# A change to a kernel

A Trainium2 kernel in Tile. Each change is traced through the code before it is run; then its result is given, and at the end why.

## The inputs

From the reference program:

~~~python
D_MODEL = 1024
BATCH = 1
SEQ = 512
DEPTH = 2
DEC_BATCH = 8
DEC_SEQ = 4
PAST_LEN = 256
PAGE_SIZE = 128
ATT_HEADS = 8
ATT_HEAD_DIM = 64
ATT_WIDTH = ATT_HEADS * ATT_HEAD_DIM
MOBA_BLOCK = 256
MOBA_TOPK = 3
MOBA_Q_CHUNK = 32
CONV_CH = 512
CONV_GROUPS = 8
CONV_LEN = 31
HGRN_HEADS = 8
HGRN_DK = 128
HGRN_DV = 128
HGRN_KEY_WIDTH = HGRN_HEADS * HGRN_DK
HGRN_VAL_WIDTH = HGRN_HEADS * HGRN_DV
HGRN_CHUNK = 64
EPS = 1e-6
AB_SPLITS = [ATT_WIDTH] * 4 + [CONV_CH] * 3
C_SPLITS = [HGRN_KEY_WIDTH, HGRN_KEY_WIDTH, HGRN_VAL_WIDTH, HGRN_VAL_WIDTH]
kernel_name = 'moba_conformer_hgrn2_hybrid_step'
_drawn_inputs = setup_inputs
def setup_inputs(seed: int = 0) -> dict:
    key = jax.random.key(seed)
    ks = jax.random.split(key, 24)
    n_pages = PAST_LEN // PAGE_SIZE
    n_used = DEC_BATCH * n_pages
    n_pool = n_used + n_used // 4
    def nrm(k, shape, s):
        return s * jax.random.normal(k, shape, jnp.float32)
    page_table = jax.random.permutation(ks[6], n_pool)[:n_used].reshape(DEC_BATCH, n_pages).astype(jnp.int32)
    return {
        'x_prompt': nrm(ks[0], (BATCH, SEQ, D_MODEL), 1.0),
        'x_sample': nrm(ks[1], (DEC_BATCH, DEC_SEQ, D_MODEL), 1.0),
        'cache_k': nrm(ks[2], (n_pool, PAGE_SIZE, ATT_HEADS, ATT_HEAD_DIM), 1.0),
        'cache_v': nrm(ks[3], (n_pool, PAGE_SIZE, ATT_HEADS, ATT_HEAD_DIM), 1.0),
        'state_conv': nrm(ks[4], (DEC_BATCH, CONV_LEN - 1, CONV_CH), 0.5),
        'state_hgrn': nrm(ks[5], (DEC_BATCH, HGRN_HEADS, HGRN_DK, HGRN_DV), 0.3),
        'page_table': page_table,
        'norm_0': 1.0 + nrm(ks[7], (D_MODEL,), 0.02),
        'w_in_0': nrm(ks[8], (D_MODEL, sum(AB_SPLITS)), D_MODEL ** -0.5),
        'q_norm_0': 1.0 + nrm(ks[9], (ATT_HEAD_DIM,), 0.02),
        'k_norm_0': 1.0 + nrm(ks[10], (ATT_HEAD_DIM,), 0.02),
        'conv_w_0': nrm(ks[11], (CONV_LEN, CONV_CH), CONV_LEN ** -0.5),
        'conv_b_0': nrm(ks[12], (CONV_CH,), 0.01),
        'conv_ln_g_0': 1.0 + nrm(ks[13], (CONV_CH,), 0.02),
        'conv_ln_b_0': nrm(ks[14], (CONV_CH,), 0.01),
        'w_out_0': nrm(ks[15], (ATT_WIDTH + CONV_CH, D_MODEL), (ATT_WIDTH + CONV_CH) ** -0.5),
        'norm_1': 1.0 + nrm(ks[16], (D_MODEL,), 0.02),
        'w_in_1': nrm(ks[17], (D_MODEL, sum(C_SPLITS)), D_MODEL ** -0.5),
        'lb_logits': nrm(ks[18], (DEPTH, HGRN_KEY_WIDTH), 0.5),
        'o_norm_1': 1.0 + nrm(ks[19], (HGRN_DV,), 0.02),
        'w_out_1': nrm(ks[20], (HGRN_VAL_WIDTH, D_MODEL), HGRN_VAL_WIDTH ** -0.5),
    }
def setup_inputs(seed=0):
    import zlib
    import numpy as np
    out = dict(_drawn_inputs(seed))
    spreads = {}
    factors = {'norm_0': 2.705,
     'q_norm_0': 8.0,
     'conv_b_0': 8.0,
     'conv_ln_g_0': 8.0,
     'conv_ln_b_0': 39.627,
     'o_norm_1': 39.623}
    for name, (base, spread) in spreads.items():
        noise = np.random.default_rng([zlib.crc32(name.encode()), seed]).standard_normal(out[name].shape)
        drawn = base * np.exp(spread * noise) if base else spread * noise
        out[name] = __import__('jax').numpy.asarray(drawn.astype(out[name].dtype))
    for name, factor in factors.items():
        out[name] = (out[name] * factor).astype(out[name].dtype)
    return out
~~~

## The kernel

This version passes the check below. Parts that the changes do not touch are left out, as marked.

~~~python
from contextlib import ExitStack
import numpy as np
import concourse.bass as bass
import concourse.tile as tile
from concourse import mybir
from concourse._compat import with_exitstack
F32 = mybir.dt.float32
F32R = mybir.dt.float32r
BF16 = mybir.dt.bfloat16
I32 = mybir.dt.int32
AF = mybir.ActivationFunctionType
ALU = mybir.AluOpType
AX = mybir.AxisListType
D = 1024
KT = 8
TP = 512
TS = 32
T = TP + TS
HALF = T // 2
NS = 8
NEG = -1.0e30
EPS = 1e-6
C_ID = 0
C_BLK = 128
C_CAUS = 256
C_SM = 384
C_EXP = 448
C_SEL = 456
C_SEL2 = 472
C_END = 600
# ... lines 31 to 43 left out
    for lag in range(4):
        lv[:, 32 * lag:32 * lag + 32] = t - s == lag
    for lag in range(1, 4):
# ... lines 47 to 52 left out
PARAMS = (("n0", 8), ("n1", 8), ("cb", 4), ("lg", 4), ("lb", 4), ("on", 1), ("lo", 16), ("qg", 1), ("cw", 124))
NPAR = sum(n for _, n in PARAMS)
@with_exitstack
def hybrid_step(ctx, tc, xt_in, cache_kt, cache_v, conv_in, hgrn_in, page_table, par_in, k_norm_0,
# ... lines 57 to 59 left out
    V, A, G, PE, SP = nc.vector, nc.scalar, nc.gpsimd, nc.tensor, nc.sync
    cp = ctx.enter_context(tc.tile_pool(name="cp", bufs=1))
    wp = ctx.enter_context(tc.tile_pool(name="wp", bufs=3))
    hp = ctx.enter_context(tc.tile_pool(name="hp", bufs=1))
    pp = ctx.enter_context(tc.tile_pool(name="pp", bufs=1, space=bass.MemoryType.PSUM))
    cnt = [0]
    def nm(s):
        cnt[0] += 1
        return f"{s}{cnt[0]}"
    def mk(pool, tag, shape, bufs, dt=F32):
        return pool.tile(shape, dt, name=nm(tag), tag=tag, bufs=bufs)
    def bank(tag, cols=512, dt=F32):
        return pp.tile([128, cols], dt, name=nm(tag), tag=tag, bufs={"g": 3, "s": 2, "t": 2, "o": 1}[tag])
    cst = cp.tile([128, C_END], F32, name="cst")
    ident = cst[:, C_ID:C_ID + 128]
    blk = cst[:, C_BLK:C_BLK + 128]
    eps = cp.tile([128, 1], F32, name="eps")
    ones = cp.tile([128, 128], F32, name="ones")
# ... lines 78 to 83 left out
    def transpose(out, in_, np_):
        PE.transpose(out, in_, ident[:np_, :np_])
    def split(hi, lo, src, eng=None):
        A.activation(hi, src, AF.Copy)
        (eng or V).tensor_tensor(lo, src, hi, op=ALU.subtract)
    def rsqrt(y, v, r, scale, eng):
        eng.tensor_scalar(v, v, scale, EPS, op0=ALU.mult, op1=ALU.add)
        eng.tensor_scalar(y.bitcast(I32), v.bitcast(I32), -0.5, float(0x5F375A86), op0=ALU.mult, op1=ALU.add)
        for _ in range(3):
            eng.tensor_tensor(r, y, y, op=ALU.mult)
            if eng is V:
                V.scalar_tensor_tensor(r, r, -0.5, v, op0=ALU.mult, op1=ALU.mult)
                V.scalar_tensor_tensor(y, r, 1.5, y, op0=ALU.add, op1=ALU.mult)
            else:
                eng.tensor_tensor(r, r, v, op=ALU.mult)
                eng.tensor_scalar(r, r, -0.5, 1.5, op0=ALU.mult, op1=ALU.add)
                eng.tensor_tensor(y, y, r, op=ALU.mult)
    HC = (slice(0, HALF), slice(HALF, T))
    TOK = [(i, 128 if i < 4 else TS, slice(i * 128, min(T, i * 128 + 128))) for i in range(5)]
    def halves(tl):
        return [[t[:, HC[hf]] for t in tl] for hf in range(2)]
    def wtile(w, col, k0=0, k1=KT):
        nk = k1 - k0
        raw = mk(wp, "wr", [128, nk, 128], 3)
        SP.dma_start(raw, w[col // 128, :, k0:k1, :])
        wh = mk(wp, "wh", [128, nk, 128], 3, F32R)
        wl = mk(wp, "wl", [128, nk, 128], 3, F32R)
        A.activation(wh, raw, AF.Copy)
        V.tensor_tensor(wl, raw, wh, op=ALU.subtract)
        return wh, wl, k0, k1
    def unit(w, a, hf):
        ps = bank("g", HALF)
        wh, wl, k0, k1 = w
        for k in range(k0, k1):
            ah, al = a[0][hf][k], a[1][hf][k]
            PE.matmul(ps, wh[:, k - k0, :], ah, start=(k == k0), stop=False)
            PE.matmul(ps, wh[:, k - k0, :], al, start=False, stop=False)
            PE.matmul(ps, wl[:, k - k0, :], ah, start=False, stop=(k == k1 - 1))
        return ps
    vecs = cp.tile([128, NPAR], F32, name="vecs")
    gk_bc = cp.tile([128, 64], F32, name="gk_bc")
    r1b = cp.tile([128, HALF], F32, name="r1b")
    pt = cp.tile([1, 16], I32, name="pt")
    gq8 = cp.tile([128, 1], F32, name="gq8")
    vidx, r0 = {}, 0
    for name, n in PARAMS:
        vidx[name] = r0
        r0 += n
    def vec(name, k=0):
        return vecs[:, vidx[name] + k:vidx[name] + k + 1]
    xTall = hp.tile([128, KT, T], F32, name="xTall")
    xT = [xTall[:, k, :] for k in range(KT)]
    hh_ = [mk(hp, "h", [128, T], 2 * KT, F32R) for _ in range(2 * KT)]
    def normed(pool, g, rb, hf):
        for k in range(KT):
            tmp = mk(pool, "tb", [128, HALF], 3)
            V.scalar_tensor_tensor(tmp, xT[k][:, HC[hf]], vec(g, k), rb, op0=ALU.mult, op1=ALU.mult)
            split(hh_[k][:, HC[hf]], hh_[KT + k][:, HC[hf]], tmp)
    h = (halves(hh_[:KT]), halves(hh_[KT:]))
    m_ = {}
    def mtile(key, dt=F32R):
        m_[key] = mk(hp, "m", [128, T], 2 * KT, dt)
        return m_[key]
    with tc.tile_pool(name="l0", bufs=1) as lp:
        def sqa(q, x):
            A.activation(q, x, AF.Square)
        def sqv(q, x):
            V.tensor_tensor(q, x, x, op=ALU.mult)
        def sqg(q, x):
            G.tensor_tensor(q, x, x, op=ALU.mult)
        def xga(k, hs):
            A.activation(xg[k][:, hs], xT[k][:, hs], AF.Copy, scale=vec("n0", k))
        def xgv(k, hs):
            V.tensor_scalar(xg[k][:, hs], xT[k][:, hs], vec("n0", k), None, op0=ALU.mult)
        SQ = (sqg, sqa, sqa, sqv)
        SQB = (sqg, sqa, sqa, sqv)
        XG = (xga, xgv, xga, xgv, xga, xgv, xga, xgv, )
        NM = (V, V, V, V, V, V, V, V, )
# ... lines 162 to 164 left out
        def rdma(i, j):
            SP.dma_start(raws[i][:, 4 * j:4 * j + 4, :], w_in_0[(2560, 2048)[i] // 128, :, 4 * j:4 * j + 4, :])
        def xdma(hf, i):
            SP.dma_start(xTall[:, 2 * i:2 * i + 2, HC[hf]], xt_in[:, 2 * i:2 * i + 2, HC[hf]])
# ... lines 169 to 179 left out
        SP.dma_start(gk_bc, bass.AP(tensor=k_norm_0.tensor, offset=k_norm_0.offset, ap=[[0, 128], [1, 64]]))
# ... lines 181 to 183 left out
        for _ in range(9):
            PE.matmul(warm, ones, ones, start=True, stop=True)
        def unit0(i, hf):
            ps = bank("g", HALF)
            for k in range(KT):
                PE.matmul(ps, raws[i][:, k, :], xg[k][:, HC[hf]], start=(k == 0), stop=(k == KT - 1))
            return ps
        def scaled(ps, hf, u):
            e = mk(lp, "rs" if u else "ct", [128, HALF], 2)
            V.tensor_tensor(e, ps, rbc[hf], op=ALU.mult)
            return e
        def unit_n(w, hf, u):
            ps = unit(w, h, hf)
            return scaled(ps, 1, u) if hf else ps
        def unit_to(out, w, hf):
            ps = unit(w, h, hf)
            if hf:
                V.tensor_tensor(out[:, HC[1]], ps, r1b, op=ALU.mult)
            else:
                A.activation(out[:, HC[0]], ps, AF.Copy)
        def norms(hf):
            pb = bank("t", HALF)
            for i in range(2):
                PE.matmul(pb, ones, sqs[hf][:, i, :], start=(i == 0), stop=(i == 1))
            A.activation(rbc[hf], pb, AF.Sqrt, scale=1.0 / D, bias=eps)
            V.reciprocal(rbc[hf], rbc[hf])
# ... lines 210 to 222 left out
        def rawsplit():
            for k in range(KT):
                A.activation(hh_[k][:, HC[1]], xT[k][:, HC[1]], AF.Copy, scale=vec("n0", k))
                V.scalar_tensor_tensor(hh_[KT + k][:, HC[1]], xT[k][:, HC[1]], vec("n0", k), hh_[k][:, HC[1]],
                                       op0=ALU.mult, op1=ALU.subtract)
        def wsplits():
            for raw in raws:
                wh = mk(wp, "wh", [128, KT, 128], 3, F32R)
                wl = mk(wp, "wl", [128, KT, 128], 3, F32R)
                A.activation(wh, raw, AF.Copy)
                V.tensor_tensor(wl, raw, wh, op=ALU.subtract)
                ws0.append((wh, wl, 0, KT))
        def norm_a():
            for k in range(KT):
                tmp = mk(lp, "tb", [128, HALF], 3)
                NM[k].tensor_tensor(tmp, xg[k][:, HC[0]], rbc[0], op=ALU.mult)
                split(hh_[k][:, HC[0]], hh_[KT + k][:, HC[0]], tmp)
# ... lines 240 to 259 left out
        identb = lp.tile([128, 128], BF16, name="identb")
        G.tensor_copy(identb, ident)
        causb = lp.tile([128, 128], BF16, name="causb")
        G.tensor_copy(causb, cst[:, C_CAUS:C_CAUS + 128])
        smb = lp.tile([128, 64], BF16, name="smb")
        G.tensor_copy(smb, cst[:, C_SM:C_SM + 64])
        qbd = lp.tile([128, 4, NS, 32], F32, name="qbd")
        G.memset(qbd, 0.0)
        ksT = lp.tile([128, 4, TS], F32, name="ksT")
        vsn = lp.tile([TS, 512], F32, name="vsn")
        gas = lp.tile([128, 4, TS], F32, name="gas")
        cw = vecs[:, vidx["cw"]:vidx["cw"] + 124]
        A.activation(cw, cw, AF.Copy, scale=0.5)
        cw = cw.rearrange("p (a b) -> p a b", a=4)
        cvs = ExitStack()
        vp = cvs.enter_context(tc.tile_pool(name="cv", bufs=1))
        us = vp.tile([128, 4, NS, 34], F32, name="us")
# ... lines 277 to 282 left out
        def ugate(pb):
            tb = mk(lp, "tb", [128, HALF], 3)
            A.activation(tb, pb, AF.Tanh, scale=0.5)
            return tb
        def uval(c, hf, tb, pa):
            m = HALF if hf == 0 else TP - HALF
            V.scalar_tensor_tensor(up[c][:, 30 + hf * HALF:30 + hf * HALF + m], tb[:, :m], 1.0, pa[:, :m],
                                   op0=ALU.add, op1=ALU.mult)
            if hf:
                V.scalar_tensor_tensor(us[:, c, :, 30:34], tb[:, m:].rearrange("p (n t) -> p n t", t=4), 1.0,
                                       pa[:, m:].rearrange("p (n t) -> p n t", t=4), op0=ALU.add, op1=ALU.mult)
        def uconv(c):
            pr = mk(vp, "pg0", [128, NS, 4, 31], 1)
            uv = us[:, c]
            win = bass.AP(tensor=uv.tensor, offset=uv.offset, ap=[list(uv.ap[0]), [34, NS], [1, 4], [1, 31]])
            V.tensor_tensor(pr, win, cw[:, c, :].unsqueeze(1).unsqueeze(1).to_broadcast([128, NS, 4, 31]), op=ALU.mult)
            V.reduce_sum(cy[c][:, TP:T], pr.rearrange("p n t j -> p (n t) j"), axis=AX.X)
            V.tensor_scalar(cy[c][:, TP:T], cy[c][:, TP:T], vec("cb", c), None, op0=ALU.add)
            V.tensor_scalar(cy[c][:, :TP], up[c][:, 0:TP], cw[:, c, 0:1], vec("cb", c), op0=ALU.mult, op1=ALU.add)
# ... lines 302 to 314 left out
        kz = [lp.tile([128, 2, TP], F32, name=f"kz{b}") for b in range(2)]
# ... lines 316 to 400 left out
        def attend(c, rq, qT, kT, vt, ga):
            po = bank("o")
            for i in range(4):
                L = 128 * (i + 1)
# ... lines 405 to 410 left out
                for hh in range(2):
# ... lines 412 to 416 left out
                    P = mk(qp, "PP", [128, 512], 3)
# ... lines 418 to 423 left out
                    PT = mk(qp, "PT", [128, 512], 3)
# ... lines 425 to 435 left out
        cu = vp.tile([128, 4, 30], F32, name="cu")
        cs = vp.tile([128, 4, NS, 30], F32, name="cs", tag="pg0")
# ... lines 438 to 443 left out
        qp = aes.enter_context(tc.tile_pool(name="qk", bufs=1))
        p0 = prep(0)
# ... lines 446 to 505 left out
        for g in range(2):
            s = bank("s", 288)
            ss_.append(s)
            for j in range(2):
                kns = []
                for n4 in range(4):
# ... lines 512 to 514 left out
                    SP.dma_start(knT, cache_kt[bass.ds(rg, 1)].rearrange("a p c t -> (a p) (c t)"))
                    kns.append(knT)
                for c in range(4):
                    for n4 in range(4):
                        PE.matmul(s[32 * n4:32 * n4 + 32, j * 128:(j + 1) * 128], qbd[:, c, 4 * g + n4, :],
                                  kns[n4][:, c * 128:(c + 1) * 128], start=(c == 0), stop=(c == 3),
                                  tile_position=(0, 32 * n4))
            PE.matmul(s[:, 256:288], identb, smb[:, 32 * g:32 * g + 32], start=True, stop=False)
            for c in range(4):
                for n4 in range(4):
                    PE.matmul(s[32 * n4:32 * n4 + 32, 256:288], qbd[:, c, 4 * g + n4, :], ksT[:, c, :],
                              start=False, stop=(c == 3), tile_position=(0, 32 * n4))
        for g in range(2):
            s = ss_[g]
            mx = mk(lp, "mx", [128, 4], 4)
            V.tensor_reduce(mx[:, 0:1], s, axis=AX.X, op=ALU.max, negate=True)
            P = mk(lp, "P", [128, 512], 2)
            A.activation(P[:, :288], s, AF.Exp, bias=mx[:, 0:1], accum_out=mx[:, 1:2])
            V.reciprocal(mx[:, 2:3], mx[:, 1:2])
            V.tensor_scalar_mul(P[:, :288], P[:, :288], mx[:, 2:3])
# ... lines 535 to 538 left out
            PT = mk(qp, "PT", [128, 512], 3)
            A.activation(PT[:, :256], pT[:, :256], AF.Copy)
            A.activation(PT[:32, 256:384], pT[:32, 256:384], AF.Copy)
            PTs.append(PT)
        oms = []
        for g in range(2):
            PT = PTs[g]
            ov = bank("s")
            PE.matmul(ov, PT[:32, 256:384], vsn, start=True, stop=False)
            for j in range(2):
                for n4 in range(4):
                    n = 4 * g + n4
                    vv = mk(lp, "kn", [128, T], 8)[:, :512]
                    rg = SP.value_load(pt[0:1, 2 * n + j:2 * n + j + 1], min_val=0, max_val=cache_v.shape[0] - 1)
                    SP.dma_start(vv, cache_v[bass.ds(rg, 1)].rearrange("a p h d -> (a p) (h d)"))
                    PE.matmul(ov[32 * n4:32 * n4 + 32, :], PT[:, 128 * j + 32 * n4:128 * j + 32 * n4 + 32], vv,
                              start=False, stop=(j == 1), tile_position=(0, 32 * n4))
            om = mk(lp, "P", [128, 512], 2)
            V.tensor_tensor(om.rearrange("p (h d) -> p h d", d=64), ov.rearrange("p (h d) -> p h d", d=64),
                            exm.unsqueeze(2).to_broadcast([128, 8, 64]), op=ALU.mult)
            oms.append(om)
        os_ps = bank("o", 128).rearrange("p (c t) -> p c t", c=4)
        for g in range(2):
            for c in range(4):
                PE.matmul(os_ps[:, c, 16 * g:16 * g + 16], oms[g][:, c * 128:(c + 1) * 128], sel, start=True, stop=True)
        oTs = lp.tile([128, 4, TS], F32, name="oTs")
        V.tensor_tensor(oTs, os_ps, gas, op=ALU.mult)
        for c in range(4):
            split(m_["h", c][:, TP:T], m_["l", c][:, TP:T], oTs[:, c])
        m = (halves([m_["h", k] for k in range(KT)]), halves([m_["l", k] for k in range(KT)]))
        r1s = [mk(lp, "rs", [128, HALF], 2), r1b]
        for hf in range(2):
            sacc = mk(lp, "tb", [128, HALF], 3)
            for c in range(KT):
                ps = unit(wtile(w_out_0, c * 128), m, hf)
                V.tensor_tensor(xT[c][:, HC[hf]], ps, xT[c][:, HC[hf]], op=ALU.add)
                if hf:
                    A.activation(hh_[c][:, HC[1]], xT[c][:, HC[1]], AF.Copy, scale=vec("n1", c))
                    V.scalar_tensor_tensor(hh_[KT + c][:, HC[1]], xT[c][:, HC[1]], vec("n1", c), hh_[c][:, HC[1]],
                                           op0=ALU.mult, op1=ALU.subtract)
                if c == 0:
                    A.activation(sacc, xT[c][:, HC[hf]], AF.Square)
                else:
                    sq = mk(lp, "ct", [128, HALF], 2)
                    A.activation(sq, xT[c][:, HC[hf]], AF.Square)
                    V.tensor_tensor(sacc, sacc, sq, op=ALU.add)
            pr_ = bank("t", HALF)
            PE.matmul(pr_, ones, sacc, start=True, stop=True)
            A.activation(r1s[hf], pr_, AF.Sqrt, scale=1.0 / D, bias=eps)
            V.reciprocal(r1s[hf], r1s[hf])
            if hf == 0:
                normed(lp, "n1", r1s[0], 0)
        aes.close()
    with tc.tile_pool(name="l1", bufs=1) as lp:
        lvt = lp.tile([128, 224], F32, name="lvt")
        SP.dma_start(lvt, lv_in)
        lvm = lvt.bitcast(I32)
        lbm = lp.tile([128, 6, 8], F32, name="lbm")
        l0 = vecs[:, vidx["lo"]:vidx["lo"] + 8]
        l1 = vecs[:, vidx["lo"] + 8:vidx["lo"] + 16]
# ... lines 599 to 610 left out
        for b in range(2):
            ad = lp.tile([128, 4, 32], F32, name=f"AD{b}")
            at = lp.tile([128, 4, 128], F32, name=f"AT{b}")
            as_ = lp.tile([128, 128], F32, name=f"AS{b}")
            vs = lp.tile([128, 128], F32, name=f"VS{b}")
            VS.append(vs)
            qs = lp.tile([128, 2, TS], F32, name=f"QS{b}")
            QS.append(qs)
            for t in (ad, at, as_, qs, vs):
                G.memset(t, 0.0)
            ADs.append(ad)
            AT.append(at)
            ADx.append(as_)
        oh = [mtile(("oh", k)) for k in range(KT)]
        ol = [mtile(("ol", k)) for k in range(KT)]
        def rep4(out, src, los, n, raw=None):
            r4 = mk(lp, "r4", [128, 4, TS], 2)
            G.tensor_copy(r4, src[:, TP:T].unsqueeze(1).to_broadcast([128, 4, TS]))
            pv = bank("t", 128)
            transpose(pv, r4.rearrange("p a t -> p (a t)"), 128)
            if raw is not None:
                V.tensor_copy(raw[:TS], pv[:TS])
            A.activation(out, pv, AF.Copy)
            for l in los:
                V.tensor_tensor(out[l:l + n], pv[l:l + n], out[l:l + n], op=ALU.subtract)
        def proj(hd):
            f, kk, qq = mk(lp, "f", [128, T], 2), mk(lp, "kk", [128, T], 2), mk(lp, "qq", [128, TP], 2)
            gg, vT = mk(lp, "gg", [128, T], 2), mk(lp, "vT", [128, T], 2)
            def ep_f(ps, hs):
                A.activation(f[:, hs], ps, AF.Sigmoid)
            qx = mk(lp, "qx", [128, T // 32, 80], 1)
            def ep_q(ps, hs):
                sg = mk(lp, "sg", [128, HALF], 4)
                A.activation(sg, ps, AF.Sigmoid)
                o = hs.start
                for a, b in ((0, 256), (256, 272)) if o == 0 else ((0, 16), (16, 272)):
                    n = max(1, (b - a) // 32)
                    t0 = (o + a) % 32
                    i0 = (o + a) // 32
                    V.tensor_tensor(qx[:, i0:i0 + n, t0:t0 + (b - a) // n], sg[:, a:b].rearrange("p (n t) -> p n t", n=n),
                                    ps[:, a:b].rearrange("p (n t) -> p n t", n=n), op=ALU.mult)
            def ep_g(ps, hs):
                sg = mk(lp, "sg", [128, HALF], 4)
                A.activation(sg, ps, AF.Sigmoid)
                V.tensor_tensor(gg[:, hs], sg, ps, op=ALU.mult)
            def ep_v(ps, hs):
                A.activation(vT[:, hs], ps, AF.Copy)
            jobs = ((1024, ep_f), (0, ep_q), (2048, ep_v), (3072, ep_g))
            for grp in (jobs[:2], jobs[2:]):
                ws = [wtile(w_in_1, col + hd * 128) for col, _ in grp]
                for hf in range(2):
                    for w, (_, ep) in zip(ws, grp):
                        ps = unit(w, h, hf)
                        if hd == 0 and hf:
                            raw = mk(lp, "sg", [128, HALF], 4)
                            V.tensor_tensor(raw, ps, r1b, op=ALU.mult)
                            ps = raw
                        ep(ps, HC[hf])
            if hd == 0:
                normed(lp, "n1", r1b, 1)
            V.tensor_scalar(f, f, lbm[:, 5, hd:hd + 1], lbm[:, 4, hd:hd + 1], op0=ALU.mult, op1=ALU.add)
            G.tensor_scalar(kk, f, -1.0, 1.0, op0=ALU.mult, op1=ALU.add)
            vt = mk(lp, "vt", [128, 512], 2)
            pv = bank("t")
            for i in range(4):
                transpose(pv[:, i * 128:(i + 1) * 128], vT[:, i * 128:(i + 1) * 128], 128)
            A.activation(vt, pv, AF.Copy)
            vs = VS[hd % 2]
            vx = mk(lp, "vx", [128, 128], 2, F32R)
            rep4(vx, vT, (32, 96), 32, vs)
            return f, kk, qx, qq, vt, vs, vx, gg
        def scan(hd, f, kk, qx, qq, vt, vs, vx, gg):
            b = hd % 2
            ad, at, as_, qs = ADs[b], AT[b], ADx[b], QS[b]
            def lag(x, l):
                return x[:, :, (0, 32, 56, 72)[l]:(32, 56, 72, 80)[l]].rearrange("p n (g t) -> p n g t", t=4 - l)
            f4 = f.rearrange("p (n g t) -> p n g t", g=8, t=4)
            for l in range(1, 4):
                V.tensor_tensor(lag(qx, l), lag(qx, l - 1)[:, :, :, 1:], f4[:, :, :, 1:5 - l], op=ALU.mult)
            qy = mk(lp, "qy", [128, T // 32, 56], 1)
            q4 = qy[:, :, 0:32].rearrange("p n (g t) -> p n g t", t=4)
            for l in range(4):
                V.tensor_tensor(q4[:, :, :, l], lag(qx, l)[:, :, :, 0], f4[:, :, :, 0], op=ALU.mult)
            pl = bank("s", 400)
            for c in range(4):
                for j in range(4):
                    t0 = c * 128 + j * 32
                    PE.matmul(pl[32 * j:32 * j + 32, c * 80:c * 80 + 80], kk[:, t0:t0 + 32], qx[:, t0 // 32],
                              start=True, stop=True, tile_position=(0, 32 * j))
            PE.matmul(pl[0:32, 320:400], kk[:, TP:T], qx[:, TP // 32], start=True, stop=True, tile_position=(0, 0))
            for l in range(4):
                m = lvm[:, 32 * l:32 * l + 32].rearrange("p (g t) -> p g t", t=4)[:, :, l:]
                V.copy_predicated(ad.rearrange("p c (g t) -> p c g t", t=4)[:, :, :, l:],
                                  m.unsqueeze(1).to_broadcast([128, 4, 8, 4 - l]),
                                  lag(pl[:, :320].rearrange("p (c x) -> p c x", c=4), l))
                V.copy_predicated(as_[:TS, :TS].rearrange("p (n g t) -> p n g t", n=1, t=4)[:, :, :, l:], m[:32].unsqueeze(1),
                                  lag(pl[:32, 320:400].unsqueeze(1), l))
            for b2 in range(2):
                A.activation(qs[:, b2].rearrange("p (j u t) -> p j u t", u=2, t=4)[:, :, b2],
                             qy[:, TP // 32, 0:32].rearrange("p (j u t) -> p j u t", u=2, t=4)[:, :, b2], AF.Copy)
            tot, hsz, tots = f, 1, None
            def blk_lag(x, l):
                a, b = ((0, 32), (32, 48), (48, 56))[l - 1]
                x = x[:, :, a:b].rearrange("p n (h x) -> p n h x", h=2)
                return x[:, :, :, 4:16] if l == 1 else x
            def quads(kk, tot):
                t4 = tot[:, :TP // 4].rearrange("p (n h j) -> p n h j", h=2, j=4)
                def by(l, j, n):
                    return t4[:, :, :, j:j + n].unsqueeze(4).to_broadcast([128, 16, 2, n, 4])
                q = qy[:, :16]
                for l in (2, 3):
                    n = 4 - l
                    V.tensor_tensor(blk_lag(q, l).rearrange("p n h (j t) -> p n h j t", t=4),
                                    blk_lag(q, l - 1)[:, :, :, 4:].rearrange("p n h (j t) -> p n h j t", t=4),
                                    by(l, 1, n), op=ALU.mult)
                qo = qq.rearrange("p (n h j t) -> p n h j t", h=2, j=4, t=4)
                qi = q[:, :, 0:32].rearrange("p n (h j t) -> p n h j t", h=2, t=4)
                G.tensor_copy(qo[:, :, :, 0], qi[:, :, :, 0])
                for l in range(1, 4):
                    V.tensor_tensor(qo[:, :, :, l], blk_lag(q, l)[:, :, :, 0:4],
                                    t4[:, :, :, 0:1].to_broadcast([128, 16, 2, 4]), op=ALU.mult)
                pl = bank("s", 224)
                for c in range(4):
                    for j in range(4):
                        t0 = c * 128 + j * 32
                        PE.matmul(pl[32 * j:32 * j + 32, c * 56:c * 56 + 56], kk[:, t0:t0 + 32], qy[:, t0 // 32],
                                  start=True, stop=True, tile_position=(0, 32 * j))
                for l in range(1, 4):
                    m = lvm[:, 32 * l + 96:32 * l + 128].rearrange("p (h x) -> p h x", h=2)[:, :, 4 * l:]
                    V.copy_predicated(ad.rearrange("p c (h x) -> p c h x", h=2)[:, :, :, 4 * l:],
                                      m.unsqueeze(1).to_broadcast([128, 4, 2, 16 - 4 * l]),
                                      blk_lag(pl.rearrange("p (c x) -> p c x", c=4), l))
            while hsz < 128:
                if hsz == 4:
                    quads(kk, tot)
                if hsz == 16:
                    pl = bank("s", 64)
                    for c in range(4):
                        for j in range(4):
                            s0 = c * 128 + j * 32
                            PE.matmul(pl[32 * j:32 * j + 16, c * 16:c * 16 + 16], kk[:, s0:s0 + 16], qq[:, s0 + 16:s0 + 32],
                                      start=True, stop=True, tile_position=(0, 32 * j))
                    for j in range(4):
                        r = slice(32 * j, 32 * j + 16)
                        A.activation(ad[r, :, 16:32], pl[r].rearrange("p (c t) -> p c t", c=4), AF.Copy)
                elif hsz > 16:
                    pl = bank("s")
                    nb, w = 128 // (2 * hsz), 2
                    for c in range(4):
                        for b2 in range(nb):
                            s0 = c * 128 + b2 * 2 * hsz
                            p0 = b2 * 64 + (c % w) * hsz
                            PE.matmul(pl[p0:p0 + hsz, c * hsz:(c + 1) * hsz], kk[:, s0:s0 + hsz],
                                      qq[:, s0 + hsz:s0 + 2 * hsz], start=True, stop=True, tile_position=(0, p0))
                    for b2 in range(nb):
                        for cw_ in range(w):
                            s0, p0 = b2 * 2 * hsz, b2 * 64 + cw_ * hsz
                            A.activation(at[s0:s0 + hsz, cw_::w, s0 + hsz:s0 + 2 * hsz],
                                         pl[p0:p0 + hsz, :4 * hsz].rearrange("p (c t) -> p c t", c=4)[:, cw_::w], AF.Copy)
                ncol = T if hsz <= 2 else TP
                nblk = ncol // (2 * hsz)
                q3 = qq[:, :TP].rearrange("p (n s t) -> p n s t", s=2, t=hsz)
                k3 = kk[:, :ncol].rearrange("p (n s t) -> p n s t", s=2, t=hsz)
                t3 = tot[:, :ncol // hsz].rearrange("p (n s) -> p n s", s=2)
                if hsz > 8:
                    V.tensor_tensor(q3[:, :, 1, :], q3[:, :, 1, :], t3[:, :, 0:1].to_broadcast([128, nblk, hsz]), op=ALU.mult)
                V.tensor_tensor(k3[:, :, 0, :], k3[:, :, 0, :], t3[:, :, 1:2].to_broadcast([128, nblk, hsz]), op=ALU.mult)
                ntot = mk(lp, f"tot{hsz}", [128, nblk], 2)
                V.tensor_tensor(ntot, t3[:, :, 0], t3[:, :, 1], op=ALU.mult)
                if hsz == 2:
                    tots = ntot[:, TP // 4:T // 4]
                tot = ntot
                hsz *= 2
                yield
            for j in range(4):
                r = slice(32 * j, 32 * j + 32)
                A.activation(at[r, :, r], ad[r], AF.Copy)
            pk = bank("t")
            for c in range(4):
                transpose(pk[:, c * 128:(c + 1) * 128], kk[:, c * 128:(c + 1) * 128], 128)
            ktk = mk(lp, "ktk", [128, 512], 1)
            A.activation(ktk, pk, AF.Copy)
            kts = mk(lp, "kts", [128, 128], 1, F32R)
            rep4(kts, kk, (64,), 64)
            psu = bank("t")
            for c in range(4):
                PE.matmul(psu[:, c * 128:(c + 1) * 128], ktk[:, c * 128:(c + 1) * 128], vt[:, c * 128:(c + 1) * 128],
                          start=True, stop=True)
            S = mk(lp, "S", [128, 512], 2)
            V.tensor_copy(S[:, 0:128], psu[:, 0:128])
            for c in range(1, 4):
                V.scalar_tensor_tensor(S[:, c * 128:(c + 1) * 128], S[:, (c - 1) * 128:c * 128], tot[:, c:c + 1],
                                       psu[:, c * 128:(c + 1) * 128], op0=ALU.mult, op1=ALU.add)
            SP.dma_start(hgrn_prompt[0, hd], S[:, 384:512])
            yield
            po = bank("o")
            for c in range(4):
                sl = slice(c * 128, (c + 1) * 128)
                PE.matmul(po[:, sl], at[:, c, :], vt[:, sl], start=True, stop=(c == 0))
                if c:
                    PE.matmul(po[:, sl], qq[:, sl], S[:, (c - 1) * 128:c * 128], start=False, stop=True)
            S0 = mk(lp, "S0", [128, NS, 128], 2)
            SP.dma_start(S0, hgrn_in[hd])
            pos = bank("s", 128)
            PE.matmul(pos, as_, vs, start=True, stop=False)
            p4 = bank("t", 128)
            for b2 in range(2):
                for j in range(4):
                    PE.matmul(p4[32 * j:32 * j + 32, :], qs[:, b2], S0[:, 2 * j + b2], start=(b2 == 0), stop=(b2 == 1),
                              tile_position=(0, 32 * j))
            c4 = mk(lp, "c4", [128, 128], 1)
            A.activation(c4, p4, AF.Copy)
            PE.matmul(pos, cst[:, C_SEL2:C_SEL2 + 128], c4, start=False, stop=True)
            for n in range(NS):
                A.activation(S0[:, n], S0[:, n], AF.Copy, scale=tots[:, n:n + 1])
            ve = mk(lp, "ve", [128, NS, 128], 1, F32R)
            G.tensor_tensor(ve, vx.unsqueeze(1).to_broadcast([128, NS, 128]),
                            exm.unsqueeze(2).to_broadcast([128, NS, 128]), op=ALU.mult)
            for g in range(2):
                pn = bank("t")
                PE.matmul(pn, kts, ve[:, 4 * g:4 * g + 4, :].rearrange("p n v -> p (n v)"), start=True, stop=True)
                V.tensor_tensor(S0[:, 4 * g:4 * g + 4], S0[:, 4 * g:4 * g + 4], pn.rearrange("p (n v) -> p n v", n=4),
                                op=ALU.add)
            SP.dma_start(hgrns_out[hd], S0)
            yield
            sq = mk(lp, "sq", [128, 128], 2)
            sd = mk(lp, "sd", [128, 24], 2)
            G.memset(sd, 1.0)
            A.activation(sq, pos, AF.Square, accum_out=sd[:, 4:5])
            for c in range(4):
                A.activation(sq, po[:, c * 128:(c + 1) * 128], AF.Square, accum_out=sd[:, c:c + 1])
            rsqrt(sd[:, 8:13], sd[:, 0:5], sd[:, 16:21], 1.0 / 128, V)
            on = mk(lp, "on", [128, 4, 128], 1)
            ons = mk(lp, "ons", [128, 128], 1)
            V.tensor_tensor(on, po.rearrange("p (c v) -> p c v", c=4), sd[:, 8:12].unsqueeze(2).to_broadcast([128, 4, 128]),
                            op=ALU.mult)
            V.tensor_scalar(ons, pos, sd[:, 12:13], None, op0=ALU.mult)
            gn = mk(lp, "gn", [128, T], 1)
            pk = bank("t")
            for c in range(4):
                transpose(pk[:, c * 128:(c + 1) * 128], on[:, c], 128)
            pks = bank("t", 128)
            transpose(pks, ons, 128)
            for p, sl in ((pk[:, :256], slice(0, 256)), (pk[:, 256:], slice(256, TP)), (pks[:, :TS], slice(TP, T))):
                V.scalar_tensor_tensor(gn[:, sl], p, vec("on"), gg[:, sl], op0=ALU.mult, op1=ALU.mult)
            for sl in (slice(0, 256), slice(256, T)):
                split(oh[hd][:, sl], ol[hd][:, sl], gn[:, sl])
        def drain(*gens):
            live = list(gens)
            while live:
                live = [g for g in live if next(g, live) is not live]
        for hd in range(6):
            drain(scan(hd, *proj(hd)))
        s6 = scan(6, *proj(6))
        for _ in range(4):
            next(s6)
        s7 = scan(7, *proj(7))
        drain(s6, s7)
        o = (halves(oh), halves(ol))
        for ph in range(2):
            for c in range(KT):
                kc = 6 if c < 4 else 7
                w = wtile(w_out_1, c * 128, *((0, kc), (kc, KT))[ph])
                for hf in range(2):
                    ps = unit(w, o, hf)
                    V.tensor_tensor(xT[c][:, HC[hf]], ps, xT[c][:, HC[hf]], op=ALU.add)
                if ph:
                    SP.dma_start(y_out[:, c, :], xT[c])
def kernel(x_prompt, x_sample, cache_k, cache_v, state_conv, state_hgrn, page_table,
           norm_0, w_in_0, q_norm_0, k_norm_0, conv_w_0, conv_b_0, conv_ln_g_0, conv_ln_b_0, w_out_0,
# ... lines 881 to 883 left out
    def arr(a):
        return np.asarray(a)
    def cols(a):
        return arr(a).reshape(-1, 128).T
    def wlay(w):
        w = arr(w)
        return w.reshape(KT, 128, w.shape[1] // 128, 128).transpose(2, 1, 0, 3)
    x = np.concatenate([arr(x_prompt).reshape(TP, D), arr(x_sample).reshape(TS, D)], axis=0)
    qn = arr(q_norm_0)
    par = np.concatenate([cols(norm_0), cols(norm_1), cols(conv_b_0), cols(conv_ln_g_0), cols(conv_ln_b_0), cols(o_norm_1),
                          cols(lb_logits), np.concatenate([qn, qn])[:, None],
                          arr(conv_w_0).reshape(31, 4, 128).transpose(2, 1, 0).reshape(128, 124)], axis=1)
    cst, lev = consts()
    ins = (
        ("xt", x.T.reshape(KT, 128, T).transpose(1, 0, 2)),
        ("cache_kt", arr(cache_k).reshape(-1, 128, 4, 128).transpose(0, 3, 2, 1)),
        ("cache_v", arr(cache_v)),
        ("conv", arr(state_conv).reshape(NS, 30, 4, 128).transpose(3, 2, 0, 1)),
        ("hgrn", arr(state_hgrn).transpose(1, 2, 0, 3)),
        ("page_table", arr(page_table)),
# ... lines 904 to 907 left out
    )
    outs = (("y", (128, KT, T)), ("k_prompt", (1, TP, 8, 64)), ("v_prompt", (1, TP, 8, 64)),
            ("k_sample", (NS, 4, 8, 64)), ("v_sample", (NS, 4, 8, 64)), ("convp", (128, 4, 30)),
            ("convs", (128, 4, NS, 30)), ("hgrn_prompt", (1, 8, 128, 128)), ("hgrns", (8, 128, NS, 128)))
    nc = _bacc.Bacc("TRN2", target_bir_lowering=False, num_devices=1)
    arrays, args = {}, []
    for name, a in ins:
        a = np.ascontiguousarray(a)
        arrays[f"in_{name}_dram"] = a
        args.append(nc.dram_tensor(f"in_{name}_dram", a.shape, mybir.dt.from_np(a.dtype), kind="ExternalInput").ap())
    for name, shape in outs:
        args.append(nc.dram_tensor(f"out_{name}_dram", shape, F32, kind="ExternalOutput").ap())
    with tile.TileContext(nc, schedule_with_timeline_sim=True) as tc:
        hybrid_step(tc, *args)
    r = _run(nc, [arrays], core_ids=[0]).results[0]
    y = r["out_y_dram"].transpose(1, 0, 2).reshape(D, T).T
    return (np.ascontiguousarray(y[:TP]).reshape(1, TP, D), np.ascontiguousarray(y[TP:]).reshape(NS, 4, D),
            r["out_k_prompt_dram"], r["out_v_prompt_dram"], r["out_k_sample_dram"], r["out_v_sample_dram"],
            np.ascontiguousarray(r["out_convp_dram"].transpose(2, 1, 0)).reshape(1, 30, 512),
            np.ascontiguousarray(r["out_convs_dram"].transpose(2, 3, 1, 0)).reshape(NS, 30, 512),
            r["out_hgrn_prompt_dram"], np.ascontiguousarray(r["out_hgrns_dram"].transpose(2, 0, 1, 3)))
~~~

## The check

Each version is built for the chip and then run in the instruction-level simulator with its race detector on. The run must end, and the outputs must be finite and agree with the reference within bounds. A version can fail by a data race, a semaphore race, a deadlock, NaN or inf, wrong values, a read of memory that it has not written, or a refusal by the build. The simulator fills memory that was never written with NaN and refuses most reads of bytes that still belong to an earlier tile. Tile gives a tile its slot at its first write; tiles of one tag take their slots in the order in which the code first writes them, while other ready work may be reordered; a deadlock over slots is found when the kernel is built.

## Change 1, to the kernel above

~~~diff
--- before.py
+++ after.py
@@ -621,8 +621,7 @@
             ADs.append(ad)
             AT.append(at)
             ADx.append(as_)
-        oh = [mtile(("oh", k)) for k in range(KT)]
-        ol = [mtile(("ol", k)) for k in range(KT)]
+        oh, ol = [None] * KT, [None] * KT
         def rep4(out, src, los, n, raw=None):
             r4 = mk(lp, "r4", [128, 4, TS], 2)
             G.tensor_copy(r4, src[:, TP:T].unsqueeze(1).to_broadcast([128, 4, TS]))
@@ -635,10 +634,10 @@
                 V.tensor_tensor(out[l:l + n], pv[l:l + n], out[l:l + n], op=ALU.subtract)
         def proj(hd):
             f, kk, qq = mk(lp, "f", [128, T], 2), mk(lp, "kk", [128, T], 2), mk(lp, "qq", [128, TP], 2)
-            gg, vT = mk(lp, "gg", [128, T], 2), mk(lp, "vT", [128, T], 2)
+            gg, vT = mtile(("gg", hd), F32), mtile(("vT", hd), F32)
             def ep_f(ps, hs):
                 A.activation(f[:, hs], ps, AF.Sigmoid)
-            qx = mk(lp, "qx", [128, T // 32, 80], 1)
+            qx = mk(lp, "qx", [128, T // 32, 80], 2)
             def ep_q(ps, hs):
                 sg = mk(lp, "sg", [128, HALF], 4)
                 A.activation(sg, ps, AF.Sigmoid)
@@ -691,24 +690,17 @@
             q4 = qy[:, :, 0:32].rearrange("p n (g t) -> p n g t", t=4)
             for l in range(4):
                 V.tensor_tensor(q4[:, :, :, l], lag(qx, l)[:, :, :, 0], f4[:, :, :, 0], op=ALU.mult)
-            pl = bank("s", 400)
-            for c in range(4):
-                for j in range(4):
-                    t0 = c * 128 + j * 32
-                    PE.matmul(pl[32 * j:32 * j + 32, c * 80:c * 80 + 80], kk[:, t0:t0 + 32], qx[:, t0 // 32],
-                              start=True, stop=True, tile_position=(0, 32 * j))
-            PE.matmul(pl[0:32, 320:400], kk[:, TP:T], qx[:, TP // 32], start=True, stop=True, tile_position=(0, 0))
-            for l in range(4):
-                m = lvm[:, 32 * l:32 * l + 32].rearrange("p (g t) -> p g t", t=4)[:, :, l:]
-                V.copy_predicated(ad.rearrange("p c (g t) -> p c g t", t=4)[:, :, :, l:],
-                                  m.unsqueeze(1).to_broadcast([128, 4, 8, 4 - l]),
-                                  lag(pl[:, :320].rearrange("p (c x) -> p c x", c=4), l))
-                V.copy_predicated(as_[:TS, :TS].rearrange("p (n g t) -> p n g t", n=1, t=4)[:, :, :, l:], m[:32].unsqueeze(1),
-                                  lag(pl[:32, 320:400].unsqueeze(1), l))
             for b2 in range(2):
                 A.activation(qs[:, b2].rearrange("p (j u t) -> p j u t", u=2, t=4)[:, :, b2],
                              qy[:, TP // 32, 0:32].rearrange("p (j u t) -> p j u t", u=2, t=4)[:, :, b2], AF.Copy)
+            S0 = mk(lp, "S0", [128, NS, 128], 2)
+            SP.dma_start(S0, hgrn_in[hd])
+            c4 = mk(lp, "c4", [128, 128], 1)
+            kv = mk(lp, "kv", [128, T], 2)
+            A.activation(kv, f, AF.Copy, scale=-1.0, bias=1.0)
             tot, hsz, tots = f, 1, None
+            def behind(ins):
+                return tc.issue_after(ins.ins)
             def blk_lag(x, l):
                 a, b = ((0, 32), (32, 48), (48, 56))[l - 1]
                 x = x[:, :, a:b].rearrange("p n (h x) -> p n h x", h=2)
@@ -730,43 +722,73 @@
                     V.tensor_tensor(qo[:, :, :, l], blk_lag(q, l)[:, :, :, 0:4],
                                     t4[:, :, :, 0:1].to_broadcast([128, 16, 2, 4]), op=ALU.mult)
                 pl = bank("s", 224)
+                pf = bank("s", 400)
+                p4 = bank("t", 128)
                 for c in range(4):
                     for j in range(4):
                         t0 = c * 128 + j * 32
-                        PE.matmul(pl[32 * j:32 * j + 32, c * 56:c * 56 + 56], kk[:, t0:t0 + 32], qy[:, t0 // 32],
-                                  start=True, stop=True, tile_position=(0, 32 * j))
+                        last = PE.matmul(pl[32 * j:32 * j + 32, c * 56:c * 56 + 56], kk[:, t0:t0 + 32], qy[:, t0 // 32],
+                                         start=True, stop=True, tile_position=(0, 32 * j))
+                with behind(last):
+                    for c in range(4):
+                        for j in range(4):
+                            t0 = c * 128 + j * 32
+                            PE.matmul(pf[32 * j:32 * j + 32, c * 80:c * 80 + 80], kv[:, t0:t0 + 32], qx[:, t0 // 32],
+                                      start=True, stop=True, tile_position=(0, 32 * j))
+                    PE.matmul(pf[0:32, 320:400], kv[:, TP:T], qx[:, TP // 32], start=True, stop=True, tile_position=(0, 0))
+                    for b2 in range(2):
+                        for j in range(4):
+                            PE.matmul(p4[32 * j:32 * j + 32, :], qs[:, b2], S0[:, 2 * j + b2], start=(b2 == 0),
+                                      stop=(b2 == 1), tile_position=(0, 32 * j))
+                A.activation(c4, p4, AF.Copy)
+                for l in range(4):
+                    m = lvm[:, 32 * l:32 * l + 32].rearrange("p (g t) -> p g t", t=4)[:, :, l:]
+                    V.copy_predicated(ad.rearrange("p c (g t) -> p c g t", t=4)[:, :, :, l:],
+                                      m.unsqueeze(1).to_broadcast([128, 4, 8, 4 - l]),
+                                      lag(pf[:, :320].rearrange("p (c x) -> p c x", c=4), l))
+                    V.copy_predicated(as_[:TS, :TS].rearrange("p (n g t) -> p n g t", n=1, t=4)[:, :, :, l:], m[:32].unsqueeze(1),
+                                      lag(pf[:32, 320:400].unsqueeze(1), l))
                 for l in range(1, 4):
                     m = lvm[:, 32 * l + 96:32 * l + 128].rearrange("p (h x) -> p h x", h=2)[:, :, 4 * l:]
                     V.copy_predicated(ad.rearrange("p c (h x) -> p c h x", h=2)[:, :, :, 4 * l:],
                                       m.unsqueeze(1).to_broadcast([128, 4, 2, 16 - 4 * l]),
                                       blk_lag(pl.rearrange("p (c x) -> p c x", c=4), l))
+            olds = []
             while hsz < 128:
                 if hsz == 4:
                     quads(kk, tot)
-                if hsz == 16:
-                    pl = bank("s", 64)
+                if hsz in (16, 32):
+                    old = mk(lp, "kv", [128, T], 2)[:, :TP].rearrange("p (a n t) -> p a n t", a=2, t=hsz)
+                    A.activation(old[:, 0], kk[:, :TP].rearrange("p (n s t) -> p n s t", s=2, t=hsz)[:, :, 0], AF.Copy)
+                    A.activation(old[:, 1], qq.rearrange("p (n s t) -> p n s t", s=2, t=hsz)[:, :, 1], AF.Copy)
+                    olds.append(old)
+                if hsz == 64:
+                    k16, k32 = olds
+                    pl = bank("s")
                     for c in range(4):
-                        for j in range(4):
-                            s0 = c * 128 + j * 32
-                            PE.matmul(pl[32 * j:32 * j + 16, c * 16:c * 16 + 16], kk[:, s0:s0 + 16], qq[:, s0 + 16:s0 + 32],
-                                      start=True, stop=True, tile_position=(0, 32 * j))
+                        s0, p0 = c * 128, (c % 2) * 64
+                        last = PE.matmul(pl[p0:p0 + 64, 192 + c * 64:256 + c * 64], kk[:, s0:s0 + 64],
+                                         qq[:, s0 + 64:s0 + 128], start=True, stop=True, tile_position=(0, p0))
+                    with behind(last):
+                        for c in range(4):
+                            for b2 in range(2):
+                                p0 = b2 * 64 + (c % 2) * 32
+                                PE.matmul(pl[p0:p0 + 32, 64 + c * 32:96 + c * 32], k32[:, 0, 2 * c + b2],
+                                          k32[:, 1, 2 * c + b2], start=True, stop=True, tile_position=(0, p0))
+                        for c in range(4):
+                            for j in range(4):
+                                PE.matmul(pl[32 * j:32 * j + 16, c * 16:c * 16 + 16], k16[:, 0, 4 * c + j],
+                                          k16[:, 1, 4 * c + j], start=True, stop=True, tile_position=(0, 32 * j))
                     for j in range(4):
                         r = slice(32 * j, 32 * j + 16)
-                        A.activation(ad[r, :, 16:32], pl[r].rearrange("p (c t) -> p c t", c=4), AF.Copy)
-                elif hsz > 16:
-                    pl = bank("s")
-                    nb, w = 128 // (2 * hsz), 2
-                    for c in range(4):
-                        for b2 in range(nb):
-                            s0 = c * 128 + b2 * 2 * hsz
-                            p0 = b2 * 64 + (c % w) * hsz
-                            PE.matmul(pl[p0:p0 + hsz, c * hsz:(c + 1) * hsz], kk[:, s0:s0 + hsz],
-                                      qq[:, s0 + hsz:s0 + 2 * hsz], start=True, stop=True, tile_position=(0, p0))
-                    for b2 in range(nb):
-                        for cw_ in range(w):
-                            s0, p0 = b2 * 2 * hsz, b2 * 64 + cw_ * hsz
-                            A.activation(at[s0:s0 + hsz, cw_::w, s0 + hsz:s0 + 2 * hsz],
-                                         pl[p0:p0 + hsz, :4 * hsz].rearrange("p (c t) -> p c t", c=4)[:, cw_::w], AF.Copy)
+                        A.activation(ad[r, :, 16:32], pl[r, :64].rearrange("p (c t) -> p c t", c=4), AF.Copy)
+                    for hz, o in ((32, 64), (64, 192)):
+                        for b2 in range(64 // hz):
+                            for cw_ in range(2):
+                                s0, p0 = b2 * 2 * hz, b2 * 64 + cw_ * hz
+                                A.activation(at[s0:s0 + hz, cw_::2, s0 + hz:s0 + 2 * hz],
+                                             pl[p0:p0 + hz, o:o + 4 * hz].rearrange("p (c t) -> p c t", c=4)[:, cw_::2],
+                                             AF.Copy)
                 ncol = T if hsz <= 2 else TP
                 nblk = ncol // (2 * hsz)
                 q3 = qq[:, :TP].rearrange("p (n s t) -> p n s t", s=2, t=hsz)
@@ -809,17 +831,8 @@
                 PE.matmul(po[:, sl], at[:, c, :], vt[:, sl], start=True, stop=(c == 0))
                 if c:
                     PE.matmul(po[:, sl], qq[:, sl], S[:, (c - 1) * 128:c * 128], start=False, stop=True)
-            S0 = mk(lp, "S0", [128, NS, 128], 2)
-            SP.dma_start(S0, hgrn_in[hd])
             pos = bank("s", 128)
             PE.matmul(pos, as_, vs, start=True, stop=False)
-            p4 = bank("t", 128)
-            for b2 in range(2):
-                for j in range(4):
-                    PE.matmul(p4[32 * j:32 * j + 32, :], qs[:, b2], S0[:, 2 * j + b2], start=(b2 == 0), stop=(b2 == 1),
-                              tile_position=(0, 32 * j))
-            c4 = mk(lp, "c4", [128, 128], 1)
-            A.activation(c4, p4, AF.Copy)
             PE.matmul(pos, cst[:, C_SEL2:C_SEL2 + 128], c4, start=False, stop=True)
             for n in range(NS):
                 A.activation(S0[:, n], S0[:, n], AF.Copy, scale=tots[:, n:n + 1])
@@ -845,16 +858,17 @@
             V.tensor_tensor(on, po.rearrange("p (c v) -> p c v", c=4), sd[:, 8:12].unsqueeze(2).to_broadcast([128, 4, 128]),
                             op=ALU.mult)
             V.tensor_scalar(ons, pos, sd[:, 12:13], None, op0=ALU.mult)
-            gn = mk(lp, "gn", [128, T], 1)
             pk = bank("t")
             for c in range(4):
                 transpose(pk[:, c * 128:(c + 1) * 128], on[:, c], 128)
             pks = bank("t", 128)
             transpose(pks, ons, 128)
             for p, sl in ((pk[:, :256], slice(0, 256)), (pk[:, 256:], slice(256, TP)), (pks[:, :TS], slice(TP, T))):
-                V.scalar_tensor_tensor(gn[:, sl], p, vec("on"), gg[:, sl], op0=ALU.mult, op1=ALU.mult)
+                V.scalar_tensor_tensor(gg[:, sl], p, vec("on"), gg[:, sl], op0=ALU.mult, op1=ALU.mult)
+            oh[hd] = mtile(("oh", hd))
+            ol[hd] = mtile(("ol", hd)) if hd < KT - 1 else mk(lp, "f", [128, T], 2, F32R)
             for sl in (slice(0, 256), slice(256, T)):
-                split(oh[hd][:, sl], ol[hd][:, sl], gn[:, sl])
+                split(oh[hd][:, sl], ol[hd][:, sl], gg[:, sl])
         def drain(*gens):
             live = list(gens)
             while live:
@@ -862,7 +876,7 @@
         for hd in range(6):
             drain(scan(hd, *proj(hd)))
         s6 = scan(6, *proj(6))
-        for _ in range(4):
+        for _ in range(6):
             next(s6)
         s7 = scan(7, *proj(7))
         drain(s6, s7)
~~~

### Trace

1. The hunks in order.
 - `oh, ol` become lists filled later.
 - `gg, vT` move from `lp` tags (2 slots each) to tag "m" (16 slots, `hp`). `qx` goes from 1 slot to 2.
 - The lag matmuls leave the start of `scan`. The `S0` DMA and the `c4` handle move there, with a new `kv` (tag "kv", 2 slots) and `behind`.
 - `quads` gains `pf` (tag "s"), `p4` (tag "t") and their copies.
 - `hsz` 16 and 32 now save operands as `old` (tag "kv"). One "s" bank at `hsz == 64` serves three sizes.
 - The later `S0`, `p4` and `c4` code goes.
 - `gn` goes and `gg` is written in place. `oh[hd]`, `ol[hd]` are made there, with `ol[7]` on tag "f".
 - Six `next(s6)` instead of four.

2. Space in `l1`. Removed: gg 2×2176, vT 2×2176 and gn 2176, giving 10880 bytes a partition. Added: one qx of 17·80·4 = 5440 and kv 2×2176 = 4352, giving 9792. The total falls by 1088 bytes.

3. Does tag "m" run out? First-write order per head is vT, gg, oh, ol (`ep_v` is before `ep_g`).
 - Head 0: the 16 layer-0 tiles are last read by the `w_out_0` units, earlier in code, so vT0 has a slot afterwards.
 - Head 3: six finished tiles, gg, and vT or oh and ol; about 9.
 - Tail order: vT6, gg6, vT7, gg7, oh6, ol6, oh7. Before vT7 there are 12 finished tiles and gg6, with vT6 perhaps still live. After vT7 and gg7 that is at most 16.
 - oh6 and ol6 need both vT slots back. These end at the `transpose` calls and the `rep4` copy in `proj`, neither of which waits for oh. Then 12+gg6+gg7+oh6+ol6 = 16.
 - oh7 needs gg6 back, which the split of head 6 gives: 14+gg7+oh7 = 16.
 The slots come from a free pool, not in rotation, so the long-lived oh0 blocks nobody. The seventeenth tile, ol7, is on "f", whose earlier tiles are last read in the `hsz == 1` trip. Its dtype is F32R, as `unit` needs.

4. Does the delayed lag product use the same values? Before, it used `kk` before any decay, made by `f, -1.0, 1.0`. Now `A.activation(kv, f, AF.Copy, scale=-1.0, bias=1.0)` forms 1−f from an `f` nobody writes later. An immediate bias is legal: the Trainium skill gives ACTIVATE scale and bias as immediates or pointers. `qx` is not written after the l=1..3 lags. The second slot lets `proj(hd+1)` write its own while this one waits.

5. `pf` bytes: rows 32j..32j+31, columns 0..319 come from 16 matmuls, and rows 0..31 of 320..399 from the sample matmul. The reads are `pf[:, :320]` and `pf[:32, 320:400]`; nothing unwritten is read. The pf predicated copies stay before the pl ones in `ad`, as before.

6. `p4`: four groups in four quadrants, each opened at b2=0 and closed at b2=1. The Trainium skill on PSUM states that the written bits are per bank and quadrant, so opening j=1 leaves j=0 intact. `S0` is still raw there, because `A.activation(S0[:, n], ...)` comes later. `qs` is written at the start of `scan`.

7. Tag "kv" per scan: kv, old16, old32 in two slots. kv ends with the pf matmuls at `hsz` 4, before old16 is made at 16. In the tail, six nexts carry s6 through trips 1, 2, 4, 8, 16, 32, so its two olds are live. Round 1 of `drain` runs s6's trip 64, which reads both, before s7 writes kv7. No circle.

8. Indices of `old`. For hsz 16, 512 = 2·16·16 and entry 4c+j is token c·128+32j, the old `s0`. For hsz 32, 512 = 2·8·32 and entry 2c+b2 is token c·128+64·b2. Both saves precede the q3 and k3 updates of their trip. In the bank, columns 0..63, 64..191 and 192..447 are disjoint and end below 512. The readers use `o` = 64 and 192 with `o + 4*hz` = 192 and 448. Rows for hz=32 are b2·64+cw·32 and for hz=64 cw·64, as written. Each matmul is a group alone, so bits cleared by another start alter no data. The `ad` block is written before `at[r, :, r]` reads it.

9. PSUM slots, the tight place. `quads` holds pl and pf together in "s", which has two slots; pl cannot go early because its copies follow pf's into `ad`. Within a single head, the preceding pos has ended in code. In the tail: round 1 is s6 trip 64 and s7 trip 1. Round 2 is s6 pk/psu/S and s7 trip 2. Round 3 is s6 po and pos, then s7 trip 4, which is quads. So pos6, pl7 and pf7 want two slots, while pos6's readers stand in round 4, later in code. Is this a deadlock?

10. pf7 waits for pos6 to end. pos6 ends with the Square into `sd` and `V.tensor_scalar(ons, pos, ...)`. These need po6, sd6, sq6 and ons, none with a new "s" tile and none from s7. They are ready work and may pass the blocked pf7; `behind` only holds pf7 and p4_7 after pl7's last matmul. The "t" order puts p4_7 before the pk6 of round 4, yet p4_7 needs only pl7, qs7 and S0_7, and pos6's release needs no "t" bank that comes after p4_7. No circle forms.

11. Does `c4` with one slot close a ring? c4_7 waits for the pos6 matmul that reads c4_6. pos6 precedes pl7 in "s" and takes its slot after s6's trip-64 bank, whose ScalarE copies wait on nothing of s7. `S0` has two slots for heads 6 and 7; head 5's is stored earlier. `qy` of head 6 ends in its own quads.

12. `gg` in place: the same element is read and written by one instruction over 0..255, 256..511 and 512..543, and the splits read it afterwards through tracked dependencies. The handle `ins.ins` given to `issue_after` has no printed definition; nothing printed contradicts it.

13. Weighing: values, indices and space agree. The riskiest access is pf7's first write beside pos6 and pl7 in a two-slot tag. It is closed by `V.tensor_scalar(ons, pos, sd[:, 12:13], ...)`, which can run without it. The forecast is a pass, with a slot deadlock at build as the main doubt.

Verdict before the run: it passes the check (chance of passing: 83 in 100).

### Result

The version passed the check. It also gave the right result on a Trainium2 chip.

## Why change 1 passed

A near version deadlocked:

~~~text
DeadlockException: Deadlock detected!
Tile kv1177_7983 (needed by I-7984, InstActivation from kernel.py::763) is waiting for a slot of tag 'kv' of pool 'l1' (bufs=2); all of that tag's slots are held by kv1170_7958, kv1175_7978.
Tile ve1220_8303 (needed by I-8304, InstTensorTensor from kernel.py::841) is waiting for a slot of tag 've' of pool 'l1' (bufs=1); all of that tag's slots are held by ve1196_8152.
Tile wh1265_8691 (needed by I-8693, InstActivation from kernel.py::111) is waiting for a slot of tag 'wh' of pool 'wp' (bufs=3); all of that tag's slots are held by wh1250_8535, wh1255_8587, wh1260_8639.
[cut]
~~~

From that version to this one:

~~~diff
--- before.py
+++ after.py
@@ -622,6 +622,5 @@
             AT.append(at)
             ADx.append(as_)
-        oh = [mtile(("oh", k)) for k in range(KT)]
-        ol = [mtile(("ol", k)) for k in range(KT)]
+        oh, ol = [None] * KT, [None] * KT
         def rep4(out, src, los, n, raw=None):
             r4 = mk(lp, "r4", [128, 4, TS], 2)
@@ -636,5 +635,5 @@
         def proj(hd):
             f, kk, qq = mk(lp, "f", [128, T], 2), mk(lp, "kk", [128, T], 2), mk(lp, "qq", [128, TP], 2)
-            gg, vT = oh[hd].bitcast(F32), ol[hd].bitcast(F32)
+            gg, vT = mtile(("gg", hd), F32), mtile(("vT", hd), F32)
             def ep_f(ps, hs):
                 A.activation(f[:, hs], ps, AF.Sigmoid)
@@ -867,6 +866,8 @@
             for p, sl in ((pk[:, :256], slice(0, 256)), (pk[:, 256:], slice(256, TP)), (pks[:, :TS], slice(TP, T))):
                 V.scalar_tensor_tensor(gg[:, sl], p, vec("on"), gg[:, sl], op0=ALU.mult, op1=ALU.mult)
+            oh[hd] = mtile(("oh", hd))
+            ol[hd] = mtile(("ol", hd)) if hd < KT - 1 else mk(lp, "f", [128, T], 2, F32R)
             for sl in (slice(0, 256), slice(256, T)):
-                split(ol[hd][:, sl], oh[hd][:, sl], gg[:, sl])
+                split(oh[hd][:, sl], ol[hd][:, sl], gg[:, sl])
         def drain(*gens):
             live = list(gens)
@@ -876,9 +877,9 @@
             drain(scan(hd, *proj(hd)))
         s6 = scan(6, *proj(6))
-        for _ in range(4):
+        for _ in range(6):
             next(s6)
         s7 = scan(7, *proj(7))
         drain(s6, s7)
-        o = (halves(ol), halves(oh))
+        o = (halves(oh), halves(ol))
         for ph in range(2):
             for c in range(KT):
~~~

The place most easily broken is tag 'kv' (two slots) in the tail, where `scan(6)` and `scan(7)` interleave. Each scan takes three: `kv`, then the `old` of trips 16 and 32. The first is done at the `pf` matmuls of trip 4; both `old` tiles stay until trip 64.

`for _ in range(6)` carries s6 through trip 32, so both its `old` tiles are written before `s7` exists. `drain(s6, s7)` then runs s6's trip 64 first, which reads both, and kv7 follows.

The near version has `range(4)`: s6 stops after trip 8. The code order becomes old16 of head 6, kv7, old32 of head 6. The third is kv1177_7983, wanted by an InstActivation, and kv1170_7958 and kv1175_7978 are old16 and kv7: the counter in the names runs old16 1170, `tot16` 1171, then `qy`, `S0`, `c4` of head 7 as 1172 to 1174, kv7 1175, `tot1` 1176, old32 1177. old16 is released only in trip 64, which needs old32. kv7 is released by the `pf` matmuls of s7, whose "s" bank comes in code after s6's trip-64 bank and `pl` of head 7, in two slots; that trip-64 bank needs old32 too. The ring closes. The 've' and 'wh' lines are likely followers.

The rule, first writes of a tag in code order and deadlock found at build, is stated under "The check". The near build gives no program.

The trace in hindsight. Step 7 decided it: it put "trips 1, 2, 4, 8, 16, 32" before kv7, which is exactly what the near version's 'kv' message shows to be needed. Steps 9 to 11 treated the "s" order and `c4` as the tightest place; step 13 ranked pf7 there as the riskiest access, though 'kv' was the tag that failed in the near version.

Recounted: 10880 against 9792 bytes, 1088 less; 12+4 = 16 tiles of "m"; bank columns end at 448. All agree.

The passing build settles the slot doubts of steps 3, 9, 10 and 11 and the unprinted handle `ins.ins` of step 12. Step 3 rested on left-out lines for the sixteen layer-0 "m" tiles. The chip result was run separately and was right.

To carry over. When two interleaved generators share a tag with few slots, write out the tag's first writes in code order for the chosen number of `next` calls, and check for each that at least one tile holding a slot can be released without the one still waiting.
